# A change to a kernel

A Trainium2 kernel in raw Bass. Each change is traced through the code before it is run; then its result is given, and at the end why.

## The inputs

From the reference program:

~~~python
D_MODEL = 1024
BATCH = 1
SEQ = 1024
DEPTH = 1
D_MIX = D_MODEL
M_HEADS = 4
M_DH = 96
M_W = M_HEADS * M_DH
M_CHUNK = 64
M_CONV = 4
A_HEADS = 6
A_KV = 2
A_DH = 64
A_W = A_HEADS * A_DH
A_KVW = A_KV * A_DH
WINDOW = 128
S_HEADS = 4
S_DH = 64
S_W = S_HEADS * S_DH
S_BLOCK = 128
EPS = 1e-6
SPLITS = (M_W, M_W, M_HEADS, M_HEADS, M_W,
          A_W, A_KVW, A_KVW, A_W,
          S_W, S_W, S_W, S_W)
N_IN = int(sum(SPLITS))
OFFSETS = tuple(int(o) for o in np.cumsum(SPLITS)[:-1])
DEPTH_2 = 2
N_EVEN = (DEPTH_2 + 1) // 2
N_ODD = DEPTH_2 // 2
NSA_HEADS = 8
HEAD_DIM = 64
KV_GROUPS = 2
HEADS_PER_GROUP = NSA_HEADS // KV_GROUPS
N_BRANCH = 3
CMP_BLOCK = 32
CMP_STRIDE = 16
CMP_HIDDEN = 128
SEL_BLOCK = 64
SEL_TOPK = 8
WINDOW_2 = 512
Q_BLOCK = 128
FORCE_BONUS = 1e4
NEG = -1e30
POOL_WIDTH = D_MODEL // 2
POOL_WINDOWS = (2, 4, 8, 16)
POOL_GROUPS = len(POOL_WINDOWS)
POOL_GROUP_DIM = POOL_WIDTH // POOL_GROUPS
NSA_WIDTH = NSA_HEADS * HEAD_DIM
CONV_WIDTH = 31
def setup_inputs(seed=0):
    out = dict(first_inputs(seed))
    for name, value in second_inputs(seed + 1).items():
        if name != "x":
            out[name + "_2"] = value
    return out
def setup_inputs(seed=0):
    import zlib
    import numpy as np
    out = dict(_drawn_inputs(seed))
    spreads = {}
    factors = {'g_post': 2.948,
     'm_conv_b': 6.396,
     'm_b_i': 64.0,
     'm_norm_g': 4.623,
     'm_skip': 7.615,
     'a_sinks': 43.937,
     'cmp_pos_k_2': 29.645,
     'conv_b_pw1_2': 6.078,
     'conv_b_dw_2': 3.332,
     'conv_ln_b_2': 6.388,
     'conv_b_pw2_2': 3.951,
     'cmp_pos_v_2': 3.131}
    for name, (base, spread) in spreads.items():
        noise = np.random.default_rng([zlib.crc32(name.encode()), seed]).standard_normal(out[name].shape)
        drawn = base * np.exp(spread * noise) if base else spread * noise
        out[name] = __import__('jax').numpy.asarray(drawn.astype(out[name].dtype))
    for name, factor in factors.items():
        out[name] = (out[name] * factor).astype(out[name].dtype)
    return out
~~~

## The kernel

This version passes the check below. Parts that the changes do not touch are left out, as marked.

~~~python
import concourse.bass as bass
from concourse import mybir
from contextlib import ExitStack
F32 = mybir.dt.float32
F32R = mybir.dt.float32r
ALU = mybir.AluOpType
ACT = mybir.ActivationFunctionType
AX = mybir.AxisListType
P = 128
S = 1024
D = 1024
KC = D // P
TB = S // P
EPS = 1e-6
LN_EPS = 1e-5
NEG = -1e30
BIGF = 3e38
M_H, M_D, M_CONV = 4, 96, 4
M_W = M_H * M_D
A_H, A_D, A_W, A_KVW = 6, 64, 384, 128
S_H, S_D, S_W = 4, 64, 256
C_MU, C_MVG, C_MZ = 0, M_W, 2 * M_W + 2 * M_H
C_AQ = C_MZ + M_W
C_AK = C_AQ + A_W
C_AZ = C_AK + 2 * A_KVW
C_SQ = C_AZ + A_W
C_SK, C_SV, C_SZ = C_SQ + S_W, C_SQ + 2 * S_W, C_SQ + 3 * S_W
VGW = M_W + 2 * M_H
N_H, N_G, N_D = 8, 2, 64
N_CMP = 63
FF = 2816
FC = FF // P
CONV_W = 31
GC = 256
G_N = FF // GC
G_T = 3 * G_N
SLOT = KC * VGW
(V_C, V_BMOD, V_GPRE, V_GPOST, V_MIX, V_FFN, V_BPW1, V_BDW, V_LNG, V_LNB, V_BPW2) = (
    0, 8, 32, 40, 48, 64, 80, 96, 104, 112, 120)
V_WDW, V_FINAL = 128, 376
V_CW, V_CB, V_NG, V_SKIP, V_PS = 384, 400, 404, 408, 412
V_POS = 416
N_COLS = 448
# ... lines 44 to 47 left out
def build(nc, x, c, w_mod, b_mod, g_pre, g_post, w_in, m_conv_w, m_conv_b, m_wq, m_wk, m_b_i, m_b_f,
# ... lines 49 to 53 left out
    with ExitStack() as ctx:
        def sb(name, shape):
            return ctx.enter_context(nc.sbuf_tensor(name, shape, F32))
        def sem(name):
            return ctx.enter_context(nc.semaphore(name))
        xt = sb("xt", [P, KC, S])
        ring = sb("ring", [P, 2, SLOT])
        sc = sb("sc", [P, 4, S])
        cols = sb("cols", [P, N_COLS])
        ident = sb("ident", [P, P])
        ones = sb("ones", [P, P])
        with ExitStack() as other:
            ht = other.enter_context(nc.sbuf_tensor("ht", [P, KC, S], F32))
            big = other.enter_context(nc.sbuf_tensor("big", [P, FC * S], F32))
            dists = other.enter_context(nc.sbuf_tensor("dists", [P, S + 640], F32))
            tri = other.enter_context(nc.sbuf_tensor("tri", [P, P], F32))
        h_part = [ctx.enter_context(nc.sbuf_tensor("h_" + part_, [P, KC, S], F32R)) for part_ in ("high", "low")]
        w_part = [ctx.enter_context(nc.sbuf_tensor("w_" + part_, [P, 2, KC * GC], F32R)) for part_ in ("high", "low")]
        act_part = [ctx.enter_context(nc.sbuf_tensor("act_" + part_, [P, 2, 2, S], F32R)) for part_ in ("high", "low")]
        PASSES = ((0, 0), (1, 0), (0, 1))
# ... lines 74 to 78 left out
        ps = ctx.enter_context(nc.psum_tensor("ps", [P, 4096], F32))
        def bank(b, n=1):
            return ps[:, 512 * b:512 * (b + n)]
        def part(a, shape=None, parts=P):
            n = 1
            for s_ in shape:
                n *= s_
            v = big[0:parts, a:a + n]
            if len(shape) == 2:
                return v.rearrange("p (a b) -> p a b", a=shape[0])
            if len(shape) == 3:
                return v.rearrange("p (a b c) -> p a b c", a=shape[0], b=shape[1])
            return v
# ... lines 92 to 133 left out
        cdist = part(21060, (TB, N_CMP))
        force = part(21568, (TB, 16))
        imp = part(21696, (16 * 6,))
        psum_p = part(21792, (2, 68))
        w2s = misc[:, 64:192].rearrange("p (w d) -> p w d", w=2)
        pw_rc = part(22064, (16,))
        zp = part(0, (KC, S + CONV_W - 1))
        zc = part(8432, (KC, S))
        tap_diag = sc[:, :, :].rearrange("p a b -> p (a b)")[:, 0:CONV_W * P].rearrange("p (t n) -> p t n", t=CONV_W)
        sg = part(16624, (S,))
        ptmp = part(17648, (S,))
        s = Signals()
        s.w_used = sem("w_used")
        s.par_in = sem("par_in")
        s.x_in = sem("x_in")
        s.small_in = sem("small_in")
        s.const_ok = sem("const_ok")
# ... lines 151 to 165 left out
        s.w_split = sem("w_split")
        s.act_hi = sem("act_hi")
        s.act_ready = sem("act_ready")
        s.pad_ok = sem("pad_ok")
        s.diag_ok = sem("diag_ok")
        s.conv_out = sem("conv_out")
        s.zc_ok_pe = sem("zc_ok_pe")
        s.zc_ok = sem("zc_ok")
        s.zc_ok_pool = sem("zc_ok_pool")
        s.g_out = sem("g_out")
        s.dve_chain = sem("dve_chain")
        s.act_chain = sem("act_chain")
        s.pool_chain = sem("pool_chain")
        s.gate_out = sem("gate_out")
        s.gate_free = sem("gate_free")
        s.up_out = sem("up_out")
        s.up_free = sem("up_free")
# ... lines 183 to 235 left out
        T_IN = len(tiles)
        tiles += [6, 2, 1, 1, 2, 1, 1, 1, 1]
        T_QK = len(tiles)
        tiles += [2]
        T_OUT = len(tiles)
        tiles += [2] * 4
        T_NIN = len(tiles)
        NIN_TILES = "kv_c w1 q q w1 k v u u".split()
        tiles += [{"kv_c": 1, "w1": 1, "q": 4, "k": 2, "v": 2, "u": 1}[kind] for kind in NIN_TILES]
        T_POOL = len(tiles)
        tiles += [1]
        T_MIX = len(tiles)
        tiles += [1] * 4
        T_F = []
# ... lines 250 to 256 left out
        def freed(t):
            split_before = sum(max(0, min(G_T, t - 1 - t0)) for t0 in T_F)
            if any(t0 <= t - 2 < t0 + G_T for t0 in T_F):
                return s.w_split, split_before
            return s.w_used, t - 1 - split_before
        def slot(t, parts=P):
            return ring[0:parts, t % 2, :]
        def tile_of(t, k, n):
            return slot(t)[:, 0:k * n].rearrange("p (k n) -> p k n", k=k)
        win_v = w_in[0].rearrange("(k p) n -> p k n", p=P)
        nin_v = nsa_w_in_2[0].rearrange("(k p) n -> p k n", p=P)
        STAGES = ("loaded attention_in attended mlstm_in mlstm_rows mlstm_qk mlstm_scanned mlstm_out "
                  "y_1 x_1 mixer_in mixer_attended mixer_turned x_2 x_3 convolved conv_normed x_4 x_5").split()
        def stage(eng, name):
            eng.drain().then_inc(s.stage_end, 1)
            eng.wait_ge(s.stage_end, 4 * (STAGES.index(name) + 1))
        J_IN = 0
        J_IN2 = J_IN + 3 + 3 + 3 + 2 + 4 + 2
        J_OUT = J_IN2 + 4 + 4 + 4
        J_NIN = J_OUT + 8
        J_MIX = J_NIN + 2 + 4 + 2 + 4 + 4
        J_PW2 = J_MIX + 8
        def a_slope(h):
            return 2.0 ** (-8.0 * (h + 1) / A_H)
        def n_slope(h):
            return 2.0 ** (-(h + 1))
        def unit(kind, i, h, q, k, w, v, dist=None, slope=1.0, gate=None, g=0, first=True, last=True):
            un = Unit()
            un.kind, un.i, un.h, un.q, un.k, un.w, un.v = kind, i, h, q, k, w, v
            un.dist, un.slope, un.gate, un.g = dist, slope, gate, g
            un.block = ("swa", "stick").index(kind) * TB + i if kind in ("swa", "stick") else 2 * TB + i
            un.first, un.last = first, last
            return un
        def rows_of(half):
            return slice(64 * half, 64 * half + 64)
# ... lines 292 to 328 left out
        N_SWA = len(swa_units)
        N_FIRST = N_SWA + len(stick_units)
        LAG, LAG_STICK = 2, 3
        N_PAR = 21
        N_F, N_PW = (0, FC + KC), FC
        N_A = (0, FC)
        N_DOWN = (8, 8 + 8 * G_N)
        LAST = 1 + 3 * (G_N - 1) + 1
        POOL_CONV, PE_CONV = (0, 3), 5
        VECTOR_CONV = [n for n in range(KC) if n not in POOL_CONV and n != PE_CONV]
        H_MUL = {0: 0, 3: 8, 5: 16, 6: 24}
        H_OK = {0: 0, 2: 8, 3: 16, 4: 24, 5: 32, 6: 40, 7: 48}
        def weights_row(n):
            return (first_rows if n < N_FIRST else second_rows)[:, n % 4, :]
        def block_end(units, i):
            return i == len(units) - 1 or units[i + 1].i != units[i].i
# ... lines 345 to 347 left out
            def load(dst, src, arrived):
                sp.dma_start(dst, src).then_inc(arrived, 16)
# ... lines 350 to 352 left out
            def rows(v, n, w=P):
                return v.rearrange("(a b) -> a b", b=w)
# ... lines 355 to 384 left out
            def tile(t, *pairs):
                if t >= 2:
                    sp.wait_ge(*freed(t))
                for dst, src in pairs:
                    load(dst, src, w_ready[t % 2])
            def joined(t, src, pieces):
                w, at, pairs = tile_of(t, KC, sum(n for _, n in pieces)), 0, []
                for c0, n in pieces:
                    pairs.append((w[:, :, at:at + n], src[:, :, c0:c0 + n]))
                    at += n
                tile(t, *pairs)
# ... lines 396 to 482 left out
        def _(pe):
            mm = pe.matmul
            def need(t):
                pe.wait_ge(w_ready[t % 2], arrives[t])
            def group(j):
                if j >= 2:
                    pe.wait_ge(g_free[j % 2], j // 2)
                return bank(2 * (j % 2), 2)
            def feature_chunk(j, w, kk, src, m, norm=None):
                o = group(j)
                for half in range(2):
                    for k in range(kk):
                        if norm is not None and half == 0:
                            pe.wait_ge(s.h_ok, H_OK[norm] + k + 1)
                        last = mm(o[0:m, 512 * half:512 * half + 512], w(k), src(k)[:, 512 * half:512 * half + 512],
                                  start=k == 0, stop=k == kk - 1)
                last.then_inc(s.g_out, 1)
            def used():
                pe.drain().then_inc(s.w_used, 1)
# ... lines 502 to 515 left out
            def norm_sum(n):
                pe.wait_ge(s.sq_used, 8 * n + 8)
                for half in range(2):
                    last = mm(bank(6 + half), ones[:, :], sc[:, 2, 512 * half:512 * half + 512], start=True, stop=True)
                last.then_inc(s.sum_done, 1)
# ... lines 521 to 528 left out
            def wide(t, n, c0, m, count, norm=None):
                w = tile_of(t, KC, n)
                for i in range(count):
                    feature_chunk(j[0], lambda k: w[:, k, c0 + m * i:c0 + m * i + m], KC, hs, m,
                                  norm if i == 0 else None)
                    j[0] += 1
            def tokens(t, n, c0, m, per, stride):
                w = tile_of(t, KC, n)
                for i in range(TB // per):
                    o = group(j[0])
                    for b in range(per):
                        for k in range(KC):
                            last = mm(o[:, stride * b:stride * b + m], ht[:, k, P * (per * i + b):P * (per * i + b) + P],
                                      w[:, k, c0:c0 + m], start=k == 0, stop=k == KC - 1)
                    last.then_inc(s.g_out, 1)
                    j[0] += 1
# ... lines 545 to 551 left out
            def attention(units, n0, lag):
                N = len(units)
# ... lines 554 to 692 left out
            def compressed_tokens(kv):
                for g in range(2):
                    pe.wait_ge(s.cmp_hid, 2 * kv + g + 1)
                    if kv:
                        pe.wait_ge(s.cmp_copied, g + 1)
                    o = (3584, 3136)[g]
                    if kv == 0:
                        last = mm(ps[0:64, o:o + N_CMP], w2s[:, 0, :], hid[:, g, 0:N_CMP], start=True, stop=True)
                    else:
                        last = mm(ps[0:N_CMP, o:o + 64], hid[:, g, 0:N_CMP], w2s[:, 1, :], start=True, stop=True)
                    last.then_inc(s.cmp_h2, 1)
# ... lines 704 to 733 left out
            stage(pe, "mixer_turned")
            def product(t0, j0, norm=None, src=hs):
                for i in range(4):
                    t = t0 + i
                    need(t)
                    w = tile_of(t, KC, 256)
                    for m in range(2):
                        feature_chunk(j0 + 2 * i + m, lambda k: w[:, k, P * m:P * m + P], KC, src, P,
                                      norm if i + m == 0 else None)
                    used()
            def two_kinds(t, m, kind, n, ready, norm=None):
                o_sem, f_sem = ((s.gate_out, s.gate_free), (s.up_out, s.up_free))[kind]
                if m == 0:
                    pe.wait_ge(w_ready[t % 2], ready)
                pe.wait_ge(f_sem, n + 1)
                w = tile_of(t, KC, 256)
                for half in range(2):
                    for k in range(KC):
                        if norm is not None and half == 0:
                            pe.wait_ge(s.h_ok, H_OK[norm] + k + 1)
                        last = mm(bank(2 * kind + half), w[:, k, P * m:P * m + P],
                                  ht[:, k, 512 * half:512 * half + 512], start=k == 0, stop=k == KC - 1)
                last.then_inc(o_sem, 1)
                if m == 1:
                    used()
# ... lines 759 to 761 left out
            def split_mm(o, part_, w, rows, start, stop):
                return mm(o, w, rows, start=start and part_ == 0, stop=stop and part_ == 2)
            def gates_and_ups(l, i, group_, norm=None):
                q = 3 * group_ - 1 if group_ else 0
                n = N_F[l] + 2 * group_
                for kind in range(2):
# ... lines 768 to 770 left out
                    if group_:
                        for m in range(2):
                            pe.wait_ge((s.gate_free, s.up_free)[kind], i * 4 + (n + m))
                            pe.wait_ge(s.down_free, i * 16 + (N_DOWN[l] + 8 * (group_ - 2) + 4 + 2 * kind + m + 1))
                    order = [(k, m, half) for m in range(2) for half in range(2) for k in range(KC)]
# ... lines 776 to 785 left out
            def downs(l, i, group_, after):
# ... lines 787 to 791 left out
                for c_ in range(KC):
                    if after and c_ < 4:
                        pe.wait_ge((s.gate_free, s.up_free)[c_ // 2], i * 4 + (N_F[l] + 2 * group_ + 2 + c_ % 2 + 2))
                    else:
                        pe.wait_ge(s.down_free, i * 16 + (N_DOWN[l] + 8 * group_ + c_ - 3))
# ... lines 797 to 803 left out
            def ffn(l, norm):
                gates_and_ups(l, 0, 0, norm)
                with nc.tensor.Fori(0, (G_N - 1) // 2) as i:
                    for r in range(2):
                        gates_and_ups(l, i, 1 + r)
                        downs(l, i, r, True)
                downs(l, 0, G_N - 1, False)
            ffn(0, 3)
            norm_sum(4)
            stage(pe, "x_3")
            for i in range(4):
                for m in range(2):
                    for kind in range(2):
                        t = T_PW1 + 2 * i + kind
                        two_kinds(t, m, kind, N_PW + 2 * i + m, arrives[t], 4 if i + m + kind == 0 else None)
            pe.wait_ge(s.diag_ok, 1)
            pe.wait_ge(s.up_free, N_PW + PE_CONV + 2)
            for half in range(2):
                for t in range(CONV_W):
                    last = mm(bank(6 + half), tap_diag[:, t, :],
                              zp[:, PE_CONV, t + 512 * half:t + 512 * half + 512], start=t == 0, stop=t == CONV_W - 1)
            last.then_inc(s.conv_out, 1)
            for k in range(KC):
                if k in POOL_CONV:
                    pe.wait_ge(s.zc_ok_pool, POOL_CONV.index(k) + 1)
                elif k == PE_CONV:
                    pe.wait_ge(s.zc_ok_pe, 1)
                else:
                    pe.wait_ge(s.zc_ok, VECTOR_CONV.index(k) + 1)
                for half in range(2):
                    last = mm(bank(4 + half), ones[:, :], zc[:, k, 512 * half:512 * half + 512],
                              start=k == 0, stop=k == KC - 1)
            last.then_inc(s.mean_done, 1)
            stage(pe, "convolved")
            for k in range(KC):
                pe.wait_ge(s.sq_ready, 8 * 5 + k + 1)
                for half in range(2):
                    last = mm(bank(6 + half), ones[:, :], sc[:, k % 2, 512 * half:512 * half + 512],
                              start=k == 0, stop=k == KC - 1)
# ... lines 843 to 859 left out
        def _(a):
            f = a.activation
            chained = [0]
            def chain(ins):
                chained[0] += 1
                ins.then_inc(s.act_chain, 1)
                a.wait_ge(s.act_chain, chained[0])
            a.wait_ge(s.cols_ok, 1)
            f(misc[:, 8:16], cols[:, V_C:V_C + 8], ACT.Silu).then_inc(s.c_act, 1)
            def square(n, k, src):
                if 8 * n + k >= 2:
                    a.wait_ge(s.sq_used, 8 * n + k - 1)
                f(sc[:, k % 2, :], src[:, k, :], ACT.Square).then_inc(s.sq_ready, 1)
            def root(n, eps=EPS):
                if n == 5:
                    a.wait_ge(s.sq_used, 8 * n + 8)
                else:
                    a.wait_ge(s.sum_done, n + 1 - (n > 5))
                f(sc[:, 3, :], bank(6, 2), ACT.Sqrt, bias=eps, scale=1.0 / D).then_inc(s.rs_ready, 1)
            for k in range(KC):
                a.wait_ge(s.tr_free, k + 1)
# ... lines 881 to 885 left out
            for k in range(KC):
                a.wait_ge(s.h_mul, k + 1)
                f(ht[:, k, :], ht[:, k, :], ACT.Identity, bias=misc[:, 16 + k:17 + k]).then_inc(s.h_ok, 1)
            def copy_out(j, jobs):
                for outs, m, per, stride, pieces, funcs, scale in jobs:
# ... lines 891 to 914 left out
            def copy_pt(n, un):
                a.wait_ge(s.pt_done, n + 1)
                if n >= 2:
                    a.wait_ge(s.pv_done, n - 1)
                e = min(P, un.w)
                blocks = (un.w + P - 1) // P
                f(sc[0:e, 2 + n % 2, 0:P * blocks], ps[0:e, 2048:2048 + P * blocks], ACT.Copy).then_inc(s.pt_copied, 1)
            def soft_attention(units, n0):
                N = len(units)
# ... lines 924 to 934 left out
            def stick_attention(units, n0):
                N = len(units)
# ... lines 937 to 1008 left out
            def queries(j, i):
                a.wait_ge(s.g_out, j + 1)
                src = bank(2 * (j % 2), 2)
                f(nq[0:64, i, :], src[0:64, :], ACT.Copy, scale=N_D ** -0.5 / n_slope(i))
                f(nq[64:128, i, :], src[64:128, :], ACT.Copy, scale=N_D ** -0.5 / n_slope(i + 4)).then_inc(g_free[j % 2], 1)
            def hidden_values(kv):
                a.wait_ge(s.cmp_bias, kv + 1)
                if kv:
                    a.wait_ge(s.cmp_h2, 2)
                for g in range(2):
                    f(hid[:, g, 0:N_CMP], ps[:, 2048 + 512 * g:2048 + 512 * g + N_CMP], ACT.Gelu_apprx_tanh,
                      bias=hbias[:, kv:kv + 1]).then_inc(s.cmp_hid, 1)
            for kv, pairs in enumerate((pairs_k, pairs_v)):
                j = J_NIN + kv
# ... lines 1023 to 1041 left out
            for g in range(4):
                a.wait_ge(s.pool_mm, g + 1)
                f(ht[:, 4 + g, :], ps[:, 2048 + 1024 * (g % 2):3072 + 1024 * (g % 2)], ACT.Copy,
                  scale=cols[:, V_PS + g:V_PS + g + 1]).then_inc(s.pool_copied, 1)
            stage(a, "mixer_turned")
            def product_squares(n, j0):
                for k in range(KC):
                    j = j0 + k
                    a.wait_ge(g_free[j % 2], j // 2 + 1)
                    square(n, k, xt)
                root(n)
            product_squares(3, J_MIX)
            stage(a, "x_2")
            def gates(l, i, group_):
                for m in range(2):
                    n = N_F[l] + 2 * group_ + m
                    a.wait_ge(s.gate_out, i * 4 + (n + 1))
                    if group_:
                        a.wait_ge(s.act_ready, i * 4 + (N_A[l] + 2 * group_ + m - 1))
                    f(sc[:, m, :], bank(2 * m, 2), ACT.Silu).then_inc(s.gate_free, 1)
            def ffn(l, norm):
                for k in range(KC):
                    a.wait_ge(s.h_mul, H_MUL[norm] + k + 1)
                    f(h_part[0][:, k, :], sc[:, k % 2, :], ACT.Copy).then_inc(s.h_hi, 1)
                gates(l, 0, 0)
                with nc.scalar.Fori(0, (G_N - 1) // 2) as i:
                    for r in range(2):
                        gates(l, i, 1 + r)
                for k in range(KC):
                    a.wait_ge(s.down_free, N_DOWN[l] + 8 * (G_N - 1) + k + 1)
                    square(norm + 1, k, xt)
                root(norm + 1)
            a.nop().then_inc(s.gate_free, 1)
            ffn(0, 3)
            stage(a, "x_3")
            for n in range(KC):
                a.wait_ge(s.gate_out, N_PW + n + 1)
                a.wait_ge(s.up_free, N_PW + n + 1)
                f(sg, bank(0, 2), ACT.Sigmoid, bias=cols[:, V_BPW1 + 8 + n:V_BPW1 + 9 + n]).then_inc(s.gate_free, 1)
                if n == 0:
                    a.wait_ge(s.h_ok, H_OK[4] + 8)
                    for t in range(CONV_W):
                        last = f(tap_diag[:, t, :], ident[:, :], ACT.Copy,
                                 scale=cols[:, V_WDW + 8 * t + PE_CONV:V_WDW + 8 * t + PE_CONV + 1])
                    last.then_inc(s.diag_ok, 1)
            a.wait_ge(s.conv_out, 1)
            f(zc[:, PE_CONV, :], bank(6, 2), ACT.Identity, bias=cols[:, V_BDW + PE_CONV:V_BDW + PE_CONV + 1])\
                .then_inc(s.zc_ok_pe, 1)
            a.wait_ge(s.mean_done, 1)
            f(sc[:, 2, :], bank(4, 2), ACT.Copy, scale=1.0 / D).then_inc(s.mean_copied, 1)
            stage(a, "convolved")
            for k in range(KC):
                a.wait_ge(s.xc_done, k + 1)
                square(5, k, zc)
            root(5, LN_EPS)
            for k in range(KC):
                a.wait_ge(s.h_mul, H_MUL[5] + k + 1)
                f(ht[:, k, :], zc[:, k, :], ACT.Silu, bias=cols[:, V_LNB + k:V_LNB + k + 1],
                  scale=cols[:, V_LNG + k:V_LNG + k + 1]).then_inc(s.h_ok, 1)
            stage(a, "conv_normed")
            product_squares(6, J_PW2)
# ... lines 1103 to 1105 left out
            for t in range(TB):
                a.wait_ge(s.ft_done, t + 1)
                if t >= 2:
                    a.wait_ge(out_done[t % 2], 16 * (t // 2))
                f(sc[:, t % 2, :], bank(2 * (t % 2), 2), ACT.Copy).then_inc(s.out_ready, 1)
        @block.vector
        def _(v):
            tt, ts, stt = v.tensor_tensor, v.tensor_scalar, v.scalar_tensor_tensor
            mul, add, sub, mx = ALU.mult, ALU.add, ALU.subtract, ALU.max
            chained = [0]
            def chain(ins):
                chained[0] += 1
                ins.then_inc(s.dve_chain, 1)
                v.wait_ge(s.dve_chain, chained[0])
            v.nop().then_inc(s.up_free, 1)
            for _ in range(KC):
                v.nop().then_inc(s.down_free, 1)
            def sum_square(n, k):
                v.wait_ge(s.sq_ready, 8 * n + k + 1)
                if k == 0:
                    v.tensor_copy(sc[:, 2, :], sc[:, 0, :]).then_inc(s.sq_used, 1)
                else:
                    v.wait_ge(s.sq_used, 8 * n + k)
                    tt(sc[:, 2, :], sc[:, 2, :], sc[:, k % 2, :], add).then_inc(s.sq_used, 1)
            def added_and_squared(n, put):
                for k in range(KC + 1):
                    if k < KC:
                        put(k)
                    if k >= 1:
                        sum_square(n, k - 1)
            v.wait_ge(s.tr_done, 1)
            v.tensor_copy(cols[:, :], ps[:, 0:N_COLS]).then_inc(s.cols_ok, 1)
            def turned(k):
                v.wait_ge(s.tr_done, k + 2)
                v.tensor_copy(xt[:, k, :], bank(2 + 2 * (k % 2), 2)).then_inc(s.tr_free, 1)
            added_and_squared(0, turned)
            v.wait_ge(s.cols_ok, 1)
            v.wait_ge(s.small_in, 80)
            v.wait_ge(s.c_act, 1)
            for k in range(KC):
                v.wait_ge(w_ready[k % 2], arrives[k])
                w = slot(k)[:, 0:3 * D]
                if k == 0:
                    ts(mod_sum, w, misc[:, 8:9], None, mul).then_inc(s.w_used, 1)
                else:
                    v.wait_ge(s.w_used, k)
                    stt(mod_sum, w, misc[:, 8 + k:9 + k], mod_sum, mul, add).then_inc(s.w_used, 1)
            v.tensor_scalar(misc[:, 56:62], misc[:, 2:8], -1.0, None, mul)
            v.wait_ge(s.mod_done, 1)
# ... lines 1155 to 1157 left out
            def root(n):
                v.wait_ge(s.rs_ready, n + 1)
                chain(v.reciprocal(sc[:, 3, :], sc[:, 3, :]))
            def scaled(src, g0, dst, gains=cols, made=s.h_ok):
                for k in range(KC):
                    stt(dst[:, k, :], src[:, k, :], gains[:, g0 + k:g0 + k + 1], sc[:, 3, :], mul, mul).then_inc(made, 1)
            root(0)
            stage(v, "loaded")
            scaled(xt, 40, ht, misc, s.h_mul)
            stage(v, "attention_in")
            def block_out(un, n):
                src = bank(6 + un.block % 2)
                t = slice(P * un.i, P * un.i + P)
                v.wait_ge(s.pv_done, n + 1)
                if un.kind == "sel":
                    ins = v.tensor_copy(no[:, :, t], src.rearrange("p (c t) -> p c t", c=4))
                else:
                    z = (az if un.kind == "swa" else sz)[:, :, t]
                    ins = tt(z, src[:, 0:P * z.shape[1]].rearrange("p (c t) -> p c t", t=P), z, mul)
                ins.then_inc(s.o_free, 1)
            def divided(n, un):
                r = stat[:, n % 16, :]
# ... lines 1180 to 1192 left out
                if un.gate is not None:
                    ts(row, row, r[:, 2:3], un.gate, mul, mul).then_inc(s.e_done, 1)
                else:
                    ts(row, row, r[:, 2:3], None, mul).then_inc(s.e_done, 1)
            def selection(un):
                pp = psum_p[:, un.g, :]
# ... lines 1199 to 1210 left out
            def soft_attention(units, n0):
                N = len(units)
# ... lines 1213 to 1231 left out
            def stick_attention(units, n0):
                N = len(units)
# ... lines 1234 to 1342 left out
            def first_added(k):
                chain(stt(ht[:, k, :], ht[:, k, :], misc[:, 48 + k:49 + k], sc[:, 3, :], mul, mul))
                tt(xt[:, k, :], xt[:, k, :], ht[:, k, :], add).then_inc(s.x_add, 1)
# ... lines 1346 to 1351 left out
            for kv in range(2):
                v.wait_ge(s.cmp_h1, kv + 1)
                v.tensor_copy(hbias[:, kv:kv + 1], ps[:, 3072:3073]).then_inc(s.cmp_bias, 1)
                for g in range(2):
# ... lines 1356 to 1359 left out
                    else:
                        ins = v.tensor_copy(vcmp[:, g, :], src[0:N_CMP, :])
                    ins.then_inc(s.cmp_copied, 1)
            v.memset(psum_p, 0.0)
            stage(v, "mixer_in")
            soft_attention(nsa_units, N_FIRST)
            stage(v, "mixer_attended")
            stage(v, "mixer_turned")
            def add_product(j0, bias, norm):
                def put(k):
                    j = j0 + k
                    v.wait_ge(s.g_out, j + 1)
                    src = bank(2 * (j % 2), 2)
                    if bias is None:
                        ins = tt(xt[:, k, :], src, xt[:, k, :], add)
                    else:
                        ins = stt(xt[:, k, :], src, cols[:, bias + k:bias + k + 1], xt[:, k, :], add, add)
                    ins.then_inc(g_free[j % 2], 1)
                added_and_squared(norm, put)
                root(norm)
            add_product(J_MIX, None, 3)
            stage(v, "x_2")
            def split_tile(l, i, q):
                t = T_F[l] + q
                v.wait_ge(w_ready[t % 2], i * 48 + arrives[t])
                raw = slot(t)[:, 0:KC * GC]
                v.tensor_copy(w_part[0][:, t % 2, :], raw).then_inc(s.w_hi, 1)
                v.wait_ge(s.w_hi, i * 6 + (G_T * l + q + 1))
                tt(w_part[1][:, t % 2, :], raw, w_part[0][:, t % 2, :].bitcast(F32), sub).then_inc(s.w_split, 1)
            def hidden(l, i, group_):
                for m in range(2):
                    n, c_ = N_F[l] + 2 * group_ + m, N_A[l] + 2 * group_ + m
                    v.wait_ge(s.up_out, i * 4 + (n + 1))
                    v.wait_ge(s.gate_free, i * 4 + (n + 2))
                    row = sc[:, 2 + m, :]
                    hi, lo = (act_part[p_][:, group_ % 2, m, :] for p_ in range(2))
                    tt(row, bank(4 + 2 * m, 2), sc[:, m, :], mul).then_inc(s.up_free, 1)
                    v.wait_ge(s.up_free, i * 4 + (n + 2))
                    v.tensor_copy(hi, row).then_inc(s.act_hi, 1)
                    v.wait_ge(s.act_hi, i * 4 + (c_ + 1))
                    tt(lo, row, hi.bitcast(F32), sub).then_inc(s.act_ready, 1)
            def add_down(l, i, group_, k):
                v.wait_ge(s.down_out, i * 16 + (N_DOWN[l] - 8 + 8 * group_ + k + 1))
                v.wait_ge(s.down_free, i * 16 + (N_DOWN[l] + 8 * (group_ - 1) + k + 1))
                tt(xt[:, k, :], bank(2 * (k % 4), 2), xt[:, k, :], add).then_inc(s.down_free, 1)
            def middle(l, i, group_, add_before=True):
                q = 3 * group_ - 1
                split_tile(l, i, q)
                if add_before:
                    for k in range(KC):
                        add_down(l, i, group_ - 2, k)
                split_tile(l, i, q + 1)
                v.wait_ge(s.gate_out, i * 4 + (N_F[l] + 2 * group_ + 2))
                split_tile(l, i, q + 2)
                hidden(l, i, group_)
            def ffn(l, norm, gain):
                t0 = T_F[l]
                split_tile(l, 0, 0)
                for k in range(KC + 1):
                    if k < KC:
                        if k >= 2:
                            v.wait_ge(s.h_ok, H_OK[norm] + k - 1)
                        stt(sc[:, k % 2, :], xt[:, k, :], cols[:, gain + k:gain + k + 1], sc[:, 3, :], mul, mul)\
                            .then_inc(s.h_mul, 1)
                    if k >= 1:
                        v.wait_ge(s.h_hi, 8 * l + k)
                        tt(h_part[1][:, k - 1, :], sc[:, (k - 1) % 2, :], h_part[0][:, k - 1, :].bitcast(F32), sub)\
                            .then_inc(s.h_ok, 1)
                split_tile(l, 0, 1)
                hidden(l, 0, 0)
                middle(l, 0, 1, add_before=False)
                middle(l, 0, 2)
                with nc.vector.Fori(0, (G_N - 3) // 2) as i:
                    for r in range(2):
                        middle(l, i, 3 + r)
                split_tile(l, 0, LAST)
                for k in range(KC):
                    add_down(l, 0, G_N - 2, k)
                added_and_squared(norm + 1, lambda k: add_down(l, 0, G_N - 1, k))
                root(norm + 1)
            ffn(0, 3, V_FFN)
            stage(v, "x_3")
            scaled(xt, V_MIX + 8, ht)
            taps = lambda t, n: cols[:, V_WDW + 8 * t + n:V_WDW + 8 * t + n + 1]
            v.wait_ge(s.pad_ok, 1)
            def gated(n):
                v.wait_ge(s.up_out, N_PW + n + 1)
                v.wait_ge(s.gate_free, N_PW + n + 2)
                stt(zp[:, n, CONV_W - 1:], bank(2, 2), cols[:, V_BPW1 + n:V_BPW1 + n + 1], sg, add, mul)\
                    .then_inc(s.up_free, 1)
            def convolve(n, t0, t1):
                if t0 == 0:
                    v.wait_ge(s.up_free, N_PW + n + 2)
                for t in range(t0, t1):
                    if t == 0:
                        ins = ts(zc[:, n, :], zp[:, n, 0:S], taps(0, n), cols[:, V_BDW + n:V_BDW + n + 1], mul, add)
                    else:
                        ins = stt(zc[:, n, :], zp[:, n, t:t + S], taps(t, n), zc[:, n, :], mul, add)
                    if t < CONV_W - 1:
                        chain(ins)
                    else:
                        ins.then_inc(s.zc_ok, 1)
            gated(0); gated(1)
            convolve(1, 0, 22); gated(2); convolve(1, 22, CONV_W)
            convolve(2, 0, 13); gated(3); convolve(2, 13, CONV_W)
            gated(4); convolve(4, 0, 21); gated(5); convolve(4, 21, CONV_W)
            gated(6); convolve(6, 0, 22); gated(7); convolve(6, 22, CONV_W)
            convolve(7, 0, CONV_W)
            stage(v, "convolved")
            v.wait_ge(s.mean_copied, 1)
            for k in range(KC):
                tt(zc[:, k, :], zc[:, k, :], sc[:, 2, :], sub).then_inc(s.xc_done, 1)
            root(5)
            for k in range(KC):
                tt(zc[:, k, :], zc[:, k, :], sc[:, 3, :], mul).then_inc(s.h_mul, 1)
            stage(v, "conv_normed")
            add_product(J_PW2, V_BPW2, 6)
# ... lines 1477 to 1481 left out
        def _(g):
            chained = [0]
            def chain(ins):
                chained[0] += 1
                ins.then_inc(s.pool_chain, 1)
                g.wait_ge(s.pool_chain, chained[0])
            def select(o, pattern, op, fill, base, mult):
                return g.affine_select(out=o, in_=o, pattern=pattern, compare_op=op, fill=fill, base=base,
                                       channel_multiplier=mult)
            g.memset(sc[:, 0, 384:512], 0.0).then_inc(s.const_ok, 1)
            g.memset(ones[:, :], 1.0)
            chain(g.memset(ident[:, :], 0.0))
            select(ident[:, :], [[-1, P]], ALU.not_equal, 1.0, 0, 1).then_inc(s.const_ok, 1)
            dist = ht[:, 0, 0:256]
            chain(g.iota(dist, [[-1, 256]], base=P, channel_multiplier=1, allow_small_or_imprecise_dtypes=True))
# ... lines 1497 to 1548 left out
            for gi_ in range(4):
# ... lines 1550 to 1560 left out
                chain(g.tensor_tensor(u[:, gi_, 16:16 + S], src[:, 16:16 + S], u[:, gi_, 16:16 + S], ALU.subtract))
            g.nop().then_inc(s.pool_d, 1)
            stage(g, "mixer_attended")
            stage(g, "mixer_turned")
            stage(g, "x_2")
            stage(g, "x_3")
            g.memset(zp[:, :, 0:CONV_W - 1], 0.0).then_inc(s.pad_ok, 1)
            g.wait_ge(s.pad_ok, 1)
            for n in POOL_CONV:
                g.wait_ge(s.up_free, N_PW + n + 2)
                taps = lambda t: cols[:, V_WDW + 8 * t + n:V_WDW + 8 * t + n + 1]
                chain(g.tensor_scalar(zc[:, n, :], zp[:, n, 0:S], taps(0), cols[:, V_BDW + n:V_BDW + n + 1],
                                      ALU.mult, ALU.add))
                for t in range(1, CONV_W):
                    chain(g.tensor_scalar(ptmp, zp[:, n, t:t + S], taps(t), 1.0, ALU.mult, ALU.mult))
                    chain(g.tensor_tensor(zc[:, n, :], zc[:, n, :], ptmp, ALU.add))
                g.nop().then_inc(s.zc_ok_pool, 1)
            stage(g, "convolved")
            for name in STAGES[STAGES.index("convolved") + 1:]:
                stage(g, name)
_INS = ["x", "c", "w_mod", "b_mod", "g_pre", "g_post", "w_in", "m_conv_w", "m_conv_b", "m_wq", "m_wk", "m_b_i", "m_b_f",
        "m_norm_g", "m_skip", "a_sinks", "w_out", "mix_norm_2", "ffn_norm_2", "nsa_w_in_2", "cmp_pos_k_2",
        "cmp_pos_v_2", "cmp_k_w1_2", "cmp_k_w2_2", "cmp_v_w1_2", "cmp_v_w2_2", "pool_w_2", "pool_scale_2",
        "mix_w_out_2", "conv_w_pw1_2", "conv_b_pw1_2", "conv_w_dw_2", "conv_b_dw_2", "conv_ln_g_2", "conv_ln_b_2",
        "conv_w_pw2_2", "conv_b_pw2_2", "ffn_w_gate_2", "ffn_w_up_2", "ffn_w_down_2", "final_norm_2"]
_OUTS = [((1, S, D), "float32")]
def kernel(**inputs):
# ... lines 1588 to 1593 left out
    for name in _INS:
        a = _np.ascontiguousarray(inputs[name])
        arrays[f"in_{name}_dram"] = a
        args.append(nc.dram_tensor(f"in_{name}_dram", a.shape, _mybir.dt.from_np(a.dtype), kind="ExternalInput").ap())
    for i, (shape, dtype) in enumerate(_OUTS):
        dt = _mybir.dt.from_np(_np.dtype(dtype))
        args.append(nc.dram_tensor(f"out_{i}_dram", shape, dt, kind="ExternalOutput").ap())
# ... lines 1601 to 1604 left out
~~~

## The check

Each version is built for the chip and then run in the instruction-level simulator with its race detector on. The run must end, and the outputs must be finite and agree with the reference within bounds. A version can fail by a data race, a semaphore race, a deadlock, NaN or inf, wrong values, a read of memory that it has not written, or a refusal by the build. The simulator fills memory that was never written with NaN and refuses most reads of bytes that still belong to an earlier tile.

## Change 1, to the kernel above

~~~diff
--- before.py
+++ after.py
@@ -31,6 +31,8 @@
 FF = 2816
 FC = FF // P
 CONV_W = 31
+HALF = (1024 + CONV_W - 1) // 2
+N_EVEN, N_ODD = 16, 15
 GC = 256
 G_N = FF // GC
 G_T = 3 * G_N
@@ -137,11 +139,16 @@
         psum_p = part(21792, (2, 68))
         w2s = misc[:, 64:192].rearrange("p (w d) -> p w d", w=2)
         pw_rc = part(22064, (16,))
-        zp = part(0, (KC, S + CONV_W - 1))
+        zp = part(0, (KC, 2, HALF))
         zc = part(8432, (KC, S))
-        tap_diag = sc[:, :, :].rearrange("p a b -> p (a b)")[:, 0:CONV_W * P].rearrange("p (t n) -> p t n", t=CONV_W)
+        sum_diag = sc[:, 0:2, :].rearrange("p a b -> p (a b)").rearrange("p (t n) -> p t n", t=N_EVEN)
+        even_diag = part(17648, (N_EVEN, P))
+        odd_diag = part(19696, (N_ODD, P))
         sg = part(16624, (S,))
-        ptmp = part(17648, (S,))
+        later = part(21616, (HALF - 1,))
+        last_later = sc[:, 2, 0:HALF - 1]
+        sum_taps = part(22144, (N_EVEN, KC))
+        both = part(17648, (512,))
         s = Signals()
         s.w_used = sem("w_used")
         s.par_in = sem("par_in")
@@ -169,9 +176,10 @@
         s.pad_ok = sem("pad_ok")
         s.diag_ok = sem("diag_ok")
         s.conv_out = sem("conv_out")
-        s.zc_ok_pe = sem("zc_ok_pe")
         s.zc_ok = sem("zc_ok")
-        s.zc_ok_pool = sem("zc_ok_pool")
+        s.taps_ok = sem("taps_ok")
+        s.parts_ok = sem("parts_ok")
+        s.both_ok = sem("both_ok")
         s.g_out = sem("g_out")
         s.dve_chain = sem("dve_chain")
         s.act_chain = sem("act_chain")
@@ -334,8 +342,7 @@
         N_A = (0, FC)
         N_DOWN = (8, 8 + 8 * G_N)
         LAST = 1 + 3 * (G_N - 1) + 1
-        POOL_CONV, PE_CONV = (0, 3), 5
-        VECTOR_CONV = [n for n in range(KC) if n not in POOL_CONV and n != PE_CONV]
+        PE_CONV = KC - 1
         H_MUL = {0: 0, 3: 8, 5: 16, 6: 24}
         H_OK = {0: 0, 2: 8, 3: 16, 4: 24, 5: 32, 6: 40, 7: 48}
         def weights_row(n):
@@ -816,23 +823,28 @@
                     for kind in range(2):
                         t = T_PW1 + 2 * i + kind
                         two_kinds(t, m, kind, N_PW + 2 * i + m, arrives[t], 4 if i + m + kind == 0 else None)
-            pe.wait_ge(s.diag_ok, 1)
-            pe.wait_ge(s.up_free, N_PW + PE_CONV + 2)
-            for half in range(2):
-                for t in range(CONV_W):
-                    last = mm(bank(6 + half), tap_diag[:, t, :],
-                              zp[:, PE_CONV, t + 512 * half:t + 512 * half + 512], start=t == 0, stop=t == CONV_W - 1)
-            last.then_inc(s.conv_out, 1)
-            for k in range(KC):
-                if k in POOL_CONV:
-                    pe.wait_ge(s.zc_ok_pool, POOL_CONV.index(k) + 1)
-                elif k == PE_CONV:
-                    pe.wait_ge(s.zc_ok_pe, 1)
-                else:
-                    pe.wait_ge(s.zc_ok, VECTOR_CONV.index(k) + 1)
+            def mean_sum(k):
+                pe.wait_ge(s.zc_ok, k + 1)
                 for half in range(2):
                     last = mm(bank(4 + half), ones[:, :], zc[:, k, 512 * half:512 * half + 512],
                               start=k == 0, stop=k == KC - 1)
+                return last
+            for k in range(5):
+                mean_sum(k)
+            pe.wait_ge(s.diag_ok, 1)
+            pe.wait_ge(s.parts_ok, 1)
+            even, odd = zp[:, PE_CONV, 0, :], zp[:, PE_CONV, 1, :]
+            for t in range(N_EVEN):
+                last = mm(bank(6), sum_diag[:, t, :], odd[:, t:t + 512], start=t == 0, stop=t == N_EVEN - 1)
+            last.then_inc(s.conv_out, 1)
+            for t in range(N_EVEN):
+                mm(bank(7), even_diag[:, t, :], even[:, t:t + 512], start=t == 0, stop=t == N_EVEN - 1)
+            pe.wait_ge(s.gate_free, N_PW + PE_CONV + 2)
+            for t in range(N_ODD):
+                last = mm(bank(0), odd_diag[:, t, :], last_later[:, t:t + 512], start=t == 0, stop=t == N_ODD - 1)
+            last.then_inc(s.conv_out, 1)
+            for k in range(5, KC):
+                last = mean_sum(k)
             last.then_inc(s.mean_done, 1)
             stage(pe, "convolved")
             for k in range(KC):
@@ -1080,13 +1092,15 @@
                 f(sg, bank(0, 2), ACT.Sigmoid, bias=cols[:, V_BPW1 + 8 + n:V_BPW1 + 9 + n]).then_inc(s.gate_free, 1)
                 if n == 0:
                     a.wait_ge(s.h_ok, H_OK[4] + 8)
+                    a.wait_ge(s.taps_ok, 1)
+                    for t in range(N_EVEN):
+                        f(sum_diag[:, t, :], ident[:, :], ACT.Copy, scale=sum_taps[:, t, PE_CONV:PE_CONV + 1])
                     for t in range(CONV_W):
-                        last = f(tap_diag[:, t, :], ident[:, :], ACT.Copy,
+                        last = f((even_diag, odd_diag)[t % 2][:, t // 2, :], ident[:, :], ACT.Copy,
                                  scale=cols[:, V_WDW + 8 * t + PE_CONV:V_WDW + 8 * t + PE_CONV + 1])
                     last.then_inc(s.diag_ok, 1)
-            a.wait_ge(s.conv_out, 1)
-            f(zc[:, PE_CONV, :], bank(6, 2), ACT.Identity, bias=cols[:, V_BDW + PE_CONV:V_BDW + PE_CONV + 1])\
-                .then_inc(s.zc_ok_pe, 1)
+            a.wait_ge(s.conv_out, 2)
+            f(both, bank(6), ACT.Identity, bias=cols[:, V_BDW + PE_CONV:V_BDW + PE_CONV + 1]).then_inc(s.both_ok, 1)
             a.wait_ge(s.mean_done, 1)
             f(sc[:, 2, :], bank(4, 2), ACT.Copy, scale=1.0 / D).then_inc(s.mean_copied, 1)
             stage(a, "convolved")
@@ -1117,6 +1131,10 @@
                 chained[0] += 1
                 ins.then_inc(s.dve_chain, 1)
                 v.wait_ge(s.dve_chain, chained[0])
+            def paired(ins):
+                chained[0] += 1
+                ins.then_inc(s.dve_chain, 1)
+                v.wait_ge(s.dve_chain, chained[0] - 1)
             v.nop().then_inc(s.up_free, 1)
             for _ in range(KC):
                 v.nop().then_inc(s.down_free, 1)
@@ -1440,31 +1458,61 @@
             ffn(0, 3, V_FFN)
             stage(v, "x_3")
             scaled(xt, V_MIX + 8, ht)
-            taps = lambda t, n: cols[:, V_WDW + 8 * t + n:V_WDW + 8 * t + n + 1]
+            pair = cols[:, V_WDW:V_WDW + 16 * N_ODD].rearrange("p (m two n) -> p m two n", two=2, n=KC)
+            tt(sum_taps[:, 0:N_ODD, :], pair[:, :, 0, :], pair[:, :, 1, :], add)
+            v.tensor_copy(sum_taps[:, N_ODD, :], cols[:, V_WDW + 16 * N_ODD:V_WDW + 16 * N_ODD + KC]).then_inc(s.taps_ok, 1)
+            v.wait_ge(s.taps_ok, 1)
             v.wait_ge(s.pad_ok, 1)
+            tap = lambda t, n: cols[:, V_WDW + 8 * t + n:V_WDW + 8 * t + n + 1]
             def gated(n):
                 v.wait_ge(s.up_out, N_PW + n + 1)
                 v.wait_ge(s.gate_free, N_PW + n + 2)
-                stt(zp[:, n, CONV_W - 1:], bank(2, 2), cols[:, V_BPW1 + n:V_BPW1 + n + 1], sg, add, mul)\
-                    .then_inc(s.up_free, 1)
-            def convolve(n, t0, t1):
-                if t0 == 0:
-                    v.wait_ge(s.up_free, N_PW + n + 2)
-                for t in range(t0, t1):
+                halves = zp[:, n, :, HALF - 512:].rearrange("p two m -> p m two")
+                stt(halves, bank(2, 2).rearrange("p (m two) -> p m two", two=2), cols[:, V_BPW1 + n:V_BPW1 + n + 1],
+                    sg.rearrange("p (m two) -> p m two", two=2), add, mul).then_inc(s.up_free, 1)
+            def differences(n, rest):
+                even, odd = zp[:, n, 0, :], zp[:, n, 1, :]
+                v.wait_ge(s.up_free, N_PW + n + 2)
+                chain(tt(rest, even[:, 1:], odd[:, 0:HALF - 1], sub))
+                return tt(even, even, odd, sub)
+            def convolve(n, steps):
+                even, odd = zp[:, n, 0, :], zp[:, n, 1, :]
+                out = zc[:, n, :].rearrange("p (m two) -> p two m", two=2)
+                acc, other_ = sc[:, 3, 0:512], sc[:, 3, 512:1024]
+                for t in steps:
                     if t == 0:
-                        ins = ts(zc[:, n, :], zp[:, n, 0:S], taps(0, n), cols[:, V_BDW + n:V_BDW + n + 1], mul, add)
+                        chain(differences(n, later))
+                        chain(ts(acc, odd[:, 0:512], sum_taps[:, 0, n:n + 1], cols[:, V_BDW + n:V_BDW + n + 1], mul, add))
+                    elif t < N_EVEN:
+                        chain(stt(acc, odd[:, t:t + 512], sum_taps[:, t, n:n + 1], acc, mul, add))
+                    elif t == N_EVEN:
+                        chain(stt(other_, later[:, 0:512], tap(1, n), acc, mul, add))
+                        paired(stt(acc, even[:, 0:512], tap(0, n), acc, mul, add))
                     else:
-                        ins = stt(zc[:, n, :], zp[:, n, t:t + S], taps(t, n), zc[:, n, :], mul, add)
-                    if t < CONV_W - 1:
-                        chain(ins)
-                    else:
-                        ins.then_inc(s.zc_ok, 1)
-            gated(0); gated(1)
-            convolve(1, 0, 22); gated(2); convolve(1, 22, CONV_W)
-            convolve(2, 0, 13); gated(3); convolve(2, 13, CONV_W)
-            gated(4); convolve(4, 0, 21); gated(5); convolve(4, 21, CONV_W)
-            gated(6); convolve(6, 0, 22); gated(7); convolve(6, 22, CONV_W)
-            convolve(7, 0, CONV_W)
+                        m = t - N_EVEN
+                        if m < N_ODD:
+                            paired(stt(other_ if m < N_ODD - 1 else out[:, 1, :], later[:, m:m + 512], tap(2 * m + 1, n),
+                                       other_, mul, add))
+                        ins = stt(acc if m < N_EVEN - 1 else out[:, 0, :], even[:, m:m + 512], tap(2 * m, n), acc, mul, add)
+                        if m < N_EVEN - 1:
+                            (paired if m < N_ODD - 1 else chain)(ins)
+                        else:
+                            ins.then_inc(s.zc_ok, 1)
+            STEPS = 2 * N_EVEN
+            gated(0)
+            convolve(0, range(0, 24)); gated(1); convolve(0, range(24, STEPS))
+            convolve(1, range(0, 20)); gated(2); convolve(1, range(20, STEPS))
+            convolve(2, range(0, 14)); gated(3); convolve(2, range(14, STEPS))
+            convolve(3, range(0, 12)); gated(4); convolve(3, range(12, STEPS))
+            convolve(4, range(0, 8)); gated(5); convolve(4, range(8, STEPS))
+            gated(6); convolve(5, range(0, 28)); gated(7)
+            differences(PE_CONV, last_later).then_inc(s.parts_ok, 1)
+            convolve(5, range(28, STEPS))
+            convolve(6, range(0, STEPS))
+            v.wait_ge(s.both_ok, 1)
+            out = zc[:, PE_CONV, :].rearrange("p (m two) -> p two m", two=2)
+            tt(out[:, 0, :], bank(7), both, add)
+            tt(out[:, 1, :], bank(0), both, add).then_inc(s.zc_ok, 1)
             stage(v, "convolved")
             v.wait_ge(s.mean_copied, 1)
             for k in range(KC):
@@ -1564,17 +1612,7 @@
             stage(g, "mixer_turned")
             stage(g, "x_2")
             stage(g, "x_3")
-            g.memset(zp[:, :, 0:CONV_W - 1], 0.0).then_inc(s.pad_ok, 1)
-            g.wait_ge(s.pad_ok, 1)
-            for n in POOL_CONV:
-                g.wait_ge(s.up_free, N_PW + n + 2)
-                taps = lambda t: cols[:, V_WDW + 8 * t + n:V_WDW + 8 * t + n + 1]
-                chain(g.tensor_scalar(zc[:, n, :], zp[:, n, 0:S], taps(0), cols[:, V_BDW + n:V_BDW + n + 1],
-                                      ALU.mult, ALU.add))
-                for t in range(1, CONV_W):
-                    chain(g.tensor_scalar(ptmp, zp[:, n, t:t + S], taps(t), 1.0, ALU.mult, ALU.mult))
-                    chain(g.tensor_tensor(zc[:, n, :], zc[:, n, :], ptmp, ALU.add))
-                g.nop().then_inc(s.zc_ok_pool, 1)
+            g.memset(zp[:, :, :, 0:HALF - 512], 0.0).then_inc(s.pad_ok, 1)
             stage(g, "convolved")
             for name in STAGES[STAGES.index("convolved") + 1:]:
                 stage(g, name)
~~~

### Trace

1. The hunks, in order.
 - Constants: `HALF` = (1024+30)//2 = 527, `N_EVEN, N_ODD` = 16, 15.
 - Views: `zp` becomes (8, 2, 527). `tap_diag` and `ptmp` go. New: `sum_diag` (sc rows 0-1), `even_diag`, `odd_diag`, `later`, `last_later` (sc row 2), `sum_taps`, `both`.
 - Semaphores: `zc_ok_pe` and `zc_ok_pool` go; `taps_ok`, `parts_ok`, `both_ok` come. `PE_CONV` becomes 7.
 - PE: `mean_sum`, and three matmul groups in banks 6, 7 and 0.
 - ACT: 16 + 31 diagonal writes, then `both`.
 - Vector: `paired`, `sum_taps`, de-interleaved `gated`, `differences`, a new `convolve` and schedule, and the last two adds.
 - Pool: one memset of the pads; its convolution is removed.

2. Views in `big`, which has 22*1024 = 22528 columns. `zp` is 8*2*527 = 8432, so 0..8432. `zc` is 8432..16624, `sg` 16624..17648, `even_diag` 17648..19696, `odd_diag` 19696..21616, `later` 21616..22142, `sum_taps` 22144..22272. None overlap except `both` at 17648..18160, which lies on `even_diag`. `sum_diag` is 2048 = 16*128 columns of sc rows 0-1. Everything fits.

3. Do FFN tensors or older views alias these bytes dangerously? `h_part`, `w_part` and `act_part` reuse the space of `ht` and `big`. Their last users are in `ffn(0, ...)`, and PE, ACT, Vector and Pool each pass `stage(..., "x_3")` with a drain and a wait for all four before the first new write. Pool's memset is also after that stage. Closed for these engines.

4. The algebra. With even[m] = zp[2m] and odd[m] = zp[2m+1], let A[m] = sum over j of (w[2j]+w[2j+1])*odd[m+j], with w[31] = 0.
 - y[2m] = A + sum of w[2j]*(even-odd)[m+j].
 - y[2m+1] = A + sum of w[2j+1]*(even[m+j+1]-odd[m+j]).
 `differences` builds `rest` = even[1:] - odd[0:526] first, then overwrites even with even - odd. The values match. Ranges: odd up to 15+511 = 526 of 527; `later` up to 14+511 = 525 of 526. The padding is 30 zeros, which is 15 in each half, and `HALF - 512` = 15. In `gated`, "p two m -> p m two" puts token 2m+two at [two, 15+m], as needed.

5. `sum_taps`. The view is "(m two n)" over columns 128..368, so pair m, two, n is tap 2m+two. The last copy takes 368..376, tap 30, ending exactly at `V_FINAL`. Does `taps_ok` cover the unincremented `tt`? The following `tensor_copy` on the same strict FIFO engine carries the increment, and it writes a different row. The Vector page describes a pipeline drain between operations but warns that drain alone does not make data visible; here a semaphore on the later instruction is also waited for, and that page reports that a semaphore or an intervening operation removes the stale read. ACT and Vector both wait `taps_ok` 1. Closed.

6. Vector accumulation, channel 0. t=0: `rest` is chained, the even difference is chained, then acc = odd*s0 + bias is chained. t=1..15: each step chains on acc. t=16: other_ = later*w1 + acc is chained, so its read of acc has ended before `paired` overwrites acc. Let that acc write be number c.
 - t=17: other_ is c+1, then a wait for c; acc is c+2 and reads acc of c, already complete; then a wait for c+1.
 - t=18: other_ is c+3 and reads c+1, complete. The pattern repeats.
 - t=30 (m=14): out[:,1] is written by `paired`; the acc step uses `chain`, so both end.
 - t=31 (m=15): out[:,0] reads the finished acc and increments `zc_ok`.
 Each dependent read has its wait.

7. Interruptions. At t=23 an acc write may be open when `gated(1)` is issued; `gated` touches only zp row 1, sg, a bias column of `cols` and banks 2 and 3. Step t=24 starts with other_, whose predecessor was waited for, and its following wait covers acc. Before `convolve(5, range(28, STEPS))`, `differences(7, last_later)` shares the counter and chains, which only strengthens the waits. On channel change, does `differences(1, later)` overwrite `later` too early? The chain at m=14 ended all reads of `later`. acc is rewritten after two chained instructions, so the m=15 read has ended too.

8. sc row 3: acc and other_ replace the reciprocal root that `scaled` reads. `scaled` is earlier on Vector, and the `taps_ok` wait comes on a later instruction. Root 5 is written after "convolved". Row 2: `norm_sum(4)` read it before "x_3"; ACT rewrites it only after `mean_done`, which follows PE's reads of `last_later`. Rows 0-1 are next written by `square(5, ...)`, past the stage. Closed.

9. Gate counts. `gate_free` has 1 from the nop, 22 from FFN 0, then one per sigmoid: after n=7 it is 31. PE's `N_PW + PE_CONV + 2` = 22+7+2 = 31, so bank 0 is overwritten only after the last sigmoid read it. `up_free` after `gated(n)` is 22+n+2, equal to the wait in `differences`. ACT's wait for `up_free` 22+n+1 still protects sg from being replaced before `gated(n-1)` ends.

10. PE banks. Means use banks 4-5 with the group left open across banks 6, 7 and 0; the PSUM page ties `first_mm` to one bank, so these starts do not clear banks 4-5. The group in bank 6 increments `conv_out` to 1, the bank 0 group to 2. Matmuls complete in program order by the TensorE page, so 2 covers bank 7 as well, and also all reads of `even_diag`. ACT waits 2 before writing `both`; Vector waits `both_ok` before reading banks 7 and 0. Those adds take one PSUM input each. PE is then in banks 4-5 only. No bank collision.

11. Could this block for ever? PE's `mean_sum(0..4)` needs `zc_ok` 1..5. Vector produces those while awaiting only gates 0..5, which PE and ACT issue earlier. `parts_ok` comes after `gated(7)`, before the end of channel 5. PE then runs the three groups without needing channels 5 or 6; ACT makes `both`; Vector finishes 5, 6 and then 7, giving `zc_ok` 6, 7, 8 for PE's last means. ACT's early `taps_ok` wait depends on `scaled`, whose inputs were ready at "x_3". No cycle.

12. Legality and first writes. `even`, `odd` and pads: Pool's memset has dims [P, 8, 2, 15] in SBUF, and Vector waits `pad_ok` before any read; PE gets that order through `parts_ok`. Diagonals are written before `diag_ok`, in FIFO order, and hold `ident` scaled by a [P, 1] column. Moving operands are 512 wide, one bank each. All Vector SBUF inputs begin at partition 0. The removed `zc_ok_pe` and `zc_ok_pool` waits vanish along with their producers in the printed lines; the total of `zc_ok` is 7+1 = 8.

13. Weighing. No fault was found. The riskiest access is `both` over `even_diag`, closed by `a.wait_ge(s.conv_out, 2)`; next is acc/other_ under `paired`, closed by the one-behind count. What remains is the left-out text and fp32 rounding of the differences, which is small. The forecast is a pass.

Verdict before the run: it passes the check (chance of passing: 88 in 100).

### Result

The version passed the check. It also gave the right result on a Trainium2 chip.

## Why change 1 passed

A near version failed with a data race:

~~~text
RaceCondition: Single-core race (core 0)
READ(sc) without proper synchronization with prior op WRITE(sc) which is DVE instruction #1853, but this READ is only synchronized with DVE instructions through #1852.
[cut]
~~~

From that version to this one:

~~~diff
--- before.py
+++ after.py
@@ -1496,5 +1496,5 @@
                         ins = stt(acc if m < N_EVEN - 1 else out[:, 0, :], even[:, m:m + 512], tap(2 * m, n), acc, mul, add)
                         if m < N_EVEN - 1:
-                            paired(ins)
+                            (paired if m < N_ODD - 1 else chain)(ins)
                         else:
                             ins.then_inc(s.zc_ok, 1)
~~~

The easiest place to break is the end of `convolve`, where two accumulators share one counter. `paired` waits only for `chained[0] - 1`, so the newest write stays open. That is enough while the two chains alternate: the step on `other_` comes between two steps on `acc`, and its wait covers the previous `acc` write.

The alternation stops at m = 15, because `if m < N_ODD:`, with `N_ODD` = 15, leaves no odd step there. The last even step then reads `acc` directly after the write of m = 14. `(paired if m < N_ODD - 1 else chain)(ins)` picks `chain` at m = 14, so that write is waited for in full.

The near version had `paired(ins)` there. Its message says a read of `sc` follows the write by DVE instruction #1853 but is synchronized only through #1852. `acc` is `sc[:, 3, 0:512]`, so #1853 is likely the m = 14 write of `acc`, #1852 the odd write to `out[:, 1, :]`, and the reader likely the m = 15 step.

The rule is in the message and in the Trainium skill's VectorE page: same-engine order does not make a read after a write safe, and without a semaphore the tail was read stale on trn2. The near version on a chip: not run.

The trace in hindsight. The forecast was right. Step 6 decided it: it ran t = 16, 17, 30 and 31 by hand and noted that at m = 14 "the acc step uses `chain`, so both end", which is exactly the line the near version lacked. Step 13 ranked `both` over `even_diag` as riskiest and the `paired` chain only second. Its remark on rounding was an estimate, and left-out text stayed a doubt; the passing check and the right chip result settle both for this version's inputs.

To carry over. When interleaved accumulation chains on the Vector engine wait one instruction behind, check the step where the shorter chain ends: the next read of the longer chain follows its own write directly and needs a full wait.
